# A change to a kernel

A Trainium2 kernel in raw Bass. Each change is traced through the code before it is run; then its result is given, and at the end why.

## The inputs

From the reference program:

~~~python
D_MODEL = 1024
BATCH = 1
SEQ = 512
DEPTH = 2
GRID_W = 64
CTX_LEN = 256
HEAD_DIM = 64
GQA_Q_HEADS = 8
GQA_KV_HEADS = 2
GQA_GROUP = GQA_Q_HEADS // GQA_KV_HEADS
DIFF_HEADS = 4
DIFF_V_DIM = 2 * HEAD_DIM
CONV_CH = 512
CONV_WIDTH = 31
D_FF = -(-8 * D_MODEL // (3 * 256)) * 256
Q_BLOCK = 128
ROPE_THETA = 10000.0
EPS = 1e-6
ATTN_SCALE = HEAD_DIM ** -0.5
GQA_Q_W = GQA_Q_HEADS * HEAD_DIM
GQA_KV_W = GQA_KV_HEADS * HEAD_DIM
DIFF_QK_W = DIFF_HEADS * 2 * HEAD_DIM
DIFF_V_W = DIFF_HEADS * DIFF_V_DIM
CONV_IN_W = 2 * CONV_CH
IN_WIDTHS = (GQA_Q_W, GQA_KV_W, GQA_KV_W, DIFF_QK_W, DIFF_QK_W, DIFF_V_W, CONV_IN_W)
D_IN = sum(IN_WIDTHS)
IN_OFFSETS = tuple(int(v) for v in np.cumsum(IN_WIDTHS)[:-1])
N_BRANCH = 3
kernel_name = "hybrid_gqa_diffattn_conformer_prefix_dit"
~~~

The reference program's inputs, by name, type and shape:

~~~text
x: float32 [1, 512, 1024]
c: float32 [1, 1024]
ctx: float32 [1, 256, 1024]
c_ctx: float32 [1024]
w_mod: float32 [2, 1024, 6144]
b_mod: float32 [2, 6144]
g_norm1: float32 [2, 1024]
w_in: float32 [2, 1024, 3328]
w_gate: float32 [2, 1024, 3072]
b_gate: float32 [2, 3072]
g_q_gqa: float32 [2, 64]
g_k_gqa: float32 [2, 64]
g_q_diff: float32 [2, 64]
g_k_diff: float32 [2, 64]
lambda_q1: float32 [2, 64]
lambda_k1: float32 [2, 64]
lambda_q2: float32 [2, 64]
lambda_k2: float32 [2, 64]
g_subln: float32 [2, 128]
w_dw: float32 [2, 31, 512]
b_dw: float32 [2, 512]
g_conv_ln: float32 [2, 512]
b_conv_ln: float32 [2, 512]
w_a: float32 [2, 512, 1024]
w_b: float32 [2, 512, 1024]
w_c: float32 [2, 512, 1024]
w_out: float32 [2, 1024, 1024]
g_norm2: float32 [2, 1024]
w_ffn_in: float32 [2, 1024, 5632]
w_ffn_out: float32 [2, 2816, 1024]
~~~

## The kernel

This version passes the check below. Parts that the changes do not touch are left out, as marked.

~~~python
from contextlib import ExitStack, contextmanager
import math
import numpy as np
import concourse.bass as bass
from concourse import mybir
F32 = mybir.dt.float32
F32R = mybir.dt.float32r
ALU = mybir.AluOpType
ACT = mybir.ActivationFunctionType
AX_X = mybir.AxisListType.X
P = 128
D = 1024
KC = D // P
DEPTH = 2
LAT, CTX = 512, 256
TOK = LAT + CTX
# ... lines 17 to 20 left out
CONV_CH, TAPS = 512, 31
CC = CONV_CH // P
PAD = TAPS // 2
TAPS4 = 8
UW = PAD + LAT + PAD + CTX + PAD + 1
D_FF = 2816
FC = D_FF // P
HEADS = 8
FILL = {
# ... lines 30 to 37 left out
GROUPS = [(0, 8), (8, 8), (16, 6)]
SLOTS, STAGES = 3, 2
EARLY = 4
AHEAD = [(1, 2, 3), (1, 2, 3, 4)]
LIGHT = [(0, 2), (0, 0), (0, 2), (5, 0)]
# ... lines 43 to 53 stand in the diff
V_BGATE = V_G + DEPTH * 2 * KC * 2
V_GQK = V_BGATE + DEPTH * 24
V_GSUB = V_GQK + DEPTH * 4
V_BDW = V_GSUB + DEPTH
V_GLN = V_BDW + DEPTH * CC
V_BLN = V_GLN + DEPTH * CC
V_LAM = V_BLN + DEPTH * CC
VECS = V_LAM + DEPTH * 4 * HEAD
# ... lines 62 to 66 left out
    def at(self, name, off=0):
        v = self.n.get(name, 0) + off
        for i, per in self.loops:
            if per.get(name):
                v = i * per[name] + v
        return v
# ... lines 73 to 84 left out
def merge_order(l):
    half = lambda q, here=True: [("mod", q, None)] if l == 0 and here else []
    mod = half(0) + half(1)
    order = [("gate", 0, j) for j in range(EARLY)]
    for b in range(2):
        for j in range(KC):
            here = b == 0 and j >= EARLY
            order += half(0, here) + ([("gate", b, j)] if b or j >= EARLY else [])
            order += half(1, here) + [("branch", b, j)]
    if l == 0:
        order += mod + [("gate", 2, 1)] + mod + [("gate", 2, 2)] + mod + [("gate", 2, 3)] + mod
    else:
        order += [("gate", 2, j) for j in AHEAD[l]]
    order += [("gate", 2, 0)]
    for j in range(KC):
# ... lines 100 to 107 stand in the diff
        w += [KC * P] * 26
# ... lines 109 to 117 stand in the diff
        return [(a, LAT - a, 0), (LAT, a + n - LAT, 1)]
    return [(a, n, 0 if a < LAT else 1)]
def build(nc, xT, vecs, consts, wdw, w_mod, w_in, w_gate, w_br, w_out, w_fi, w_fo, out):
    x_next = nc.dram_tensor("x_next", (P, KC, LAT), F32).ap()
    with ExitStack() as ctx:
        def sb(name, shape, dt):
            return ctx.enter_context(nc.sbuf_tensor(name, shape, dt))
        sems = {}
        def S(name):
            if name not in sems:
                sems[name] = ctx.enter_context(nc.semaphore("s_" + name))
            return sems[name]
# ... lines 130 to 133 left out
        WHI = sb("WHI", [P, SLOTS, KC * P], F32R)
        WLO = sb("WLO", [P, SLOTS, KC * P], F32R)
        STG = sb("STG", [P, STAGES, KC * P], F32)
        X = sb("X", [P, KC, TOK], F32)
        M = sb("M", [P, KC * TOK], F32)
        U = sb("U", [P, CC * UW], F32)
        G = sb("G", [P, TOK], F32)
        T = sb("T", [P, TOK], F32)
        R = sb("R", [P, TOK], F32)
        V = sb("V", [P, V_LAM], F32)
        K = sb("K", [P, CONSTS], F32)
        WDW = sb("WDW", [P, DEPTH, CC, 4 * TAPS4], F32)
        MOD = sb("MOD", [P, DEPTH, 6, KC, 2], F32)
        A = sb("A", [P, DEPTH, 2, KC, 2], F32)
        SCX = sb("SCX", [P, 4 * KC + P - 4], F32R)
# ... lines 149 to 154 stand in the diff
        RLN = sb("RLN", [P, 2], F32)
        v4 = lambda t, o, a, b: t[:, o:o + a * b].rearrange("p (a b) -> p a b", b=b)
        cat = lambda t, k, n=TOK: v4(t, k * n, 1, n)[:, 0, :]
        QB = RB[:, 0:4 * TOK].rearrange("p (b s t) -> p b s t", b=2, s=2)
        KB = RB[:, 4 * TOK:8 * TOK].rearrange("p (b s t) -> p b s t", b=2, s=2)
        VB = RB[:, 8 * TOK:12 * TOK].rearrange("p (b s k d) -> p b s k d", b=2, s=2, k=6)
        PT = RB[:, 12 * TOK:16 * TOK].rearrange("p (s k q) -> p s k q", s=2, k=6)
        PTS = [[PT[:, s] for s in range(2)],
               [v4(RB, o * TOK, 6, 256) for o in (6, 10)]]
# ... lines 164 to 166 left out
        MOD1 = MOD[:, :, :, :, :].rearrange("p l a k s -> p (l a k s)")
        MM = M[:, 0:KC * TOK].rearrange("p (k t) -> p k t", k=KC)
        PR = M[:, 0:4 * TOK].rearrange("p (n t) -> p n t", n=4)
        XG = M[:, 4 * TOK:6 * TOK].rearrange("p (n t) -> p n t", n=2)
        XS = M[:, 6 * TOK:8 * TOK].rearrange("p (n t) -> p n t", n=2)
        OSQ, ORS = T[:, 512:768], T[:, 0:512].rearrange("p (n q) -> p n q", n=2)
        MROW = [R[0:4, 64 + MOD_GROUP * i:64 + MOD_GROUP * (i + 1)] for i in range(2)]
        FROW = [G[0:2, 16 + 256 * i:16 + 256 * (i + 1)] for i in range(2)]
# ... lines 175 to 181 stand in the diff
        ps = lambda n, w: ctx.enter_context(nc.psum_tensor(n, [P, w], F32))
        acc = [ps("acc0", 512), ps("acc1", 512)]
        aux = [ps("aux0", 512), ps("aux1", 512)]
        sco = [ps("sco0", 1024), ps("sco1", 1024)]
# ... lines 186 to 207 left out
        def next_tiles(l, j):
            wide, slim = ranges(l, True), ranges(l, False)
# ... lines 210 to 213 left out
        def slot_ends(l, j):
            fill, done, out, total = FILL[l, kind_of(j)], 0, [], 0
            ends = [(name, r, r == len(rngs) - 1) for name, rngs in next_tiles(l, j) for r in range(len(rngs))]
            for n in fill:
                total += n
                out.append(ends[done:total // KC])
                done = total // KC
            assert done == len(ends) and total == KC * done
            return out
        def last_slots(l, j):
            return {name: s for s, ends in enumerate(slot_ends(l, j)) for name, _, last in ends if last}
        def glu_count(l, j):
            pieces = [len(stream_pieces(0, n_tok(k))) for k in range(DEPTH)]
# ... lines 227 to 234 stand in the diff
            return dict(tile=2, acc=2 * nr(l))
        def madds(l, b, j):
            return 1 + sum(2 * KC * nr(k) for k in range(l)) + ((b - 1) * KC + j + 1) * nr(l)
        def ahead_store(l, j, a, w):
            if l:
                return X[:, AHEAD[l].index(j), a:a + w]
            o = CC * XW + AHEAD[l].index(j) * n_tok(l) + a
# ... lines 242 to 246 left out
        def wait_read(eng, c, kind, *backs):
            for back in backs:
                b, n = c.pair(kind, -back)
                eng.wait_ge(S(f"{kind}_free{b}"), n + 2)
# ... lines 251 to 273 left out
        at = {}
# ... lines 275 to 278 left out
        def _(sp):
            c = Counts(banks)
            def tile(src, n):
                t = c.at("tile")
                s = t % STAGES
                for h, (a, w) in enumerate(halves(n)):
                    if t >= STAGES:
                        sp.wait_ge(S("w_split"), 2 * (t - STAGES) + h + 1)
                        if h == 0 and tile_width[t - STAGES] < tile_width[t]:
# ... lines 288 to 293 stand in the diff
            sp.dma_start(V[:, :], vecs[:, 0:V_LAM]).then_inc(S("vecs"), 16)
            sp.dma_start(LAMS, vecs[:, V_LAM:VECS]).then_inc(S("lams"), 16)
            sp.dma_start(K[:, K_ONES:CONSTS], consts[:, K_ONES:CONSTS]).then_inc(S("consts"), 16)
            first_groups(0)
            sp.dma_start(X[:, :, :], xT).then_inc(S("x"), 16)
            for i in range(1, MOD_FIRST // 2):
                first_groups(i)
            mods = 2 * MOD_FIRST
            for l in range(DEPTH):
                for t in [0, 2, 1, 3, *range(4, 10)]:
                    tile(w_in[l, t], KC * P)
                    if l and t == 3:
                        sp.wait_ge(S("x_done"), l)
                        sp.dma_start(x_next, X[:, :, 0:LAT]).then_inc(S("saved"), 16)
                    if l == 0 and t == 2:
                        sp.dma_start(K[:, 0:K_ONES], consts[:, 0:K_ONES]).then_inc(S("angles"), 16)
                        sp.dma_start(WDW[:, :, :, 0:TAPS], wdw).then_inc(S("wdw"), 16)
# ... lines 311 to 313 left out
                for kind, b, j in merge_order(l):
# ... lines 315 to 321 left out
                    if kind == "branch" and (b, j) == (2, KC - 1):
                        sp.wait_ge(S("madd"), madds(l, 2, AHEAD[l][-1]))
                        sp.wait_ge(S("c_split"), CC * (l + 1))
                        if l:
                            sp.wait_ge(S("saved"), 16)
                for j in c.repeat(sp, 4, per_out(l)):
# ... lines 328 to 330 left out
                    if l == 0:
                        sp.dma_start(X[:, ks, :], xT[:, ks, :]).then_inc(S(f"x_back{j}"), 16)
                    else:
                        sp.dma_start(X[:, ks, 0:LAT], x_next[:, ks, :]).then_inc(S(f"x_back{j}"), 16)
# ... lines 335 to 349 stand in the diff
            sp.wait_ge(S("stored"), 16 * KC)
        @block.gpsimd
        def _(pool):
            c = Counts(banks)
            def split(n):
                t = c.at("tile")
                s, g = t % SLOTS, t % STAGES
                for h, (a, w) in enumerate(halves(n)):
                    pool.wait_ge(S("w_hi"), 2 * t + h + 1)
                    nc.gpsimd.tensor_tensor(WLO[:, s, a:a + w], STG[:, g, a:a + w], WHI[:, s, a:a + w].bitcast(F32),
                                            ALU.subtract).then_inc(S("w_split"), 1)
                c.step("tile")
            nc.gpsimd.memset(EC[:, 0:1], EPS).then_inc(S("ec"), 1)
            nc.gpsimd.memset(EC[:, 1:2], HEAD * EPS).then_inc(S("ec"), 1)
            nc.gpsimd.memset(EC[:, 2:3], 0.0).then_inc(S("ec"), 1)
            nc.gpsimd.memset(WDW[:, :, :, TAPS:4 * TAPS4], 0.0).then_inc(S("wdw_zero"), 1)
            nc.gpsimd.memset(SCX[:, :].bitcast(F32), 0.0).then_inc(S("scx_zero"), 1)
            nc.gpsimd.memset(T[:, :], 0.0).then_inc(S("t_zero"), 1)
# ... lines 368 to 375 stand in the diff
                    for s in range(2):
# ... lines 377 to 390 stand in the diff
            c = Counts(banks)
            mod_halves = Counts(banks)
# ... lines 393 to 401 left out
            def close_acc(mm, b):
                mm.then_inc(S("acc_full"), 1)
# ... lines 404 to 412 left out
            def close_aux(mm):
                mm.then_inc(S("aux_full"), 1)
# ... lines 415 to 417 left out
            def wait_free(kind, *uses):
                for u in uses:
                    b, n = banks[kind][u]
                    pe.wait_ge(S(f"{kind}_free{b}"), n + 2)
# ... lines 422 to 427 left out
            def tile(kn, moving, rngs, ready=None, between=None, name=None, where=None, gate=False):
                s = c.at("tile") % SLOTS
                where = where or (len(rngs) - 1, kn // 2)
                for n, (a, w) in enumerate(rngs):
                    dst = open_aux() if gate else open_acc()
                    for k in range(kn):
                        if n == 0 and k in (0, kn // 2):
                            wait_half(k // (kn // 2))
                        if ready and n == 0:
                            pe.wait_ge(S(ready[0]), ready[1] + k + 1)
                        if between and (n, k) == where:
                            between()
                        mm = product(dst[:, 0:w], WHI[:, s, k * P:(k + 1) * P], WLO[:, s, k * P:(k + 1) * P],
                                     moving(0, k)[:, a:a + w], moving(1, k)[:, a:a + w], k == 0, k == kn - 1)
                    at[name, n] = c.at("aux" if gate else "acc")
                    if gate:
                        close_aux(mm)
                    else:
                        close_acc(mm, acc.index(dst))
                tile_end.append(("aux_full", c.at("aux")) if gate else ("acc_full", c.at("acc") + 1))
                c.step("tile")
            def tile_pair(rngs, others, ready, name, other, sem="h_ready", lag=0):
# ... lines 450 to 452 left out
                for step in range(KC + lag):
                    for n, k in enumerate((step, step - lag)):
# ... lines 455 to 461 left out
                        for i, (dst, (a, w)) in enumerate(zip(odsts, others) if n else zip(dsts, rngs)):
                            mm = product(dst[:, 0:w], WHI[:, s, k * P:(k + 1) * P], WLO[:, s, k * P:(k + 1) * P],
# ... lines 464 to 473 left out
            def normed(s, k):
                return H[:, s, k, :]
            def mid(s, k):
# ... lines 477 to 479 left out
            def branch_tile(l, b, j, between=None):
                tile(CC, lambda s, k: PAIR[:, HOME[4 * (b % 2) + k], s, :], ranges(l, False), name=(l, b, j, "br"),
                     ready=("bsplit", 8 * l + 4 * b) if b < 2 else ("c_split", CC * l), between=between)
            def mod_groups(l, k):
                for _ in range(k if l == 0 else 0):
                    mod_half(0)
                    mod_half(1)
            def turn_pending():
                while c.at("turn") < c.at("mod"):
                    turn_mod()
# ... lines 490 to 496 left out
            def tile_chunks(name, rngs):
                s = c.at("tile") % SLOTS
                for n, (a, w) in enumerate(rngs):
                    dst = open_acc()
                    for k in range(KC):
                        if n == 0 and k in (0, KC // 2):
                            wait_half(k // (KC // 2))
                        mm = product(dst[:, 0:w], WHI[:, s, k * P:(k + 1) * P], WLO[:, s, k * P:(k + 1) * P],
# ... lines 505 to 512 left out
            def mod_half(q):
                g = c.at("mod")
                if q == 0 and g >= 2:
                    pe.wait_ge(S("mod_row"), g)
                s = c.at("tile") % SLOTS
                row = 512 * (g % 2)
                for k in range(4):
                    if k % 2 == 0:
                        wait_half(k // 2)
                    for w in (WHI, WLO):
                        mm = nc.tensor.matmul(sco[0][:, row:row + MOD_GROUP], SCX[:, 4 * (4 * q + k):4 * (4 * q + k) + P],
                                              w[:, s, k * MOD_GROUP:(k + 1) * MOD_GROUP],
                                              start=(q == k == 0 and w is WHI), stop=(q == 1 and k == 3 and w is WLO))
                mm.then_inc(S("mod_full"), 1)
                mod_halves.step("mod")
                tile_end.append(("mod_full", mod_halves.at("mod") + 1))
                c.step("tile")
                c.step("mod", q)
            def turn_mod():
                g = c.at("turn")
                c.step("turn")
                pe.wait_ge(S("mod_row"), g + 2)
                pe.wait_ge(S("mod_sum"), g + 1)
                pe.sem_inc(S("pe_turn"), 1)
# ... lines 537 to 542 stand in the diff
                    at[name, i] = c.at("aux")
                    close_aux(nc.tensor.matmul(open_aux()[:, 0:w], BLOCK, XS[:, p, a:a + w], start=True, stop=True))
            def turn_v(name, uses):
# ... lines 546 to 552 left out
            def scores(l, g, j, q, k0):
# ... lines 554 to 557 left out
                for a, w, o in ([(0, LAT, 0), (LAT, CTX, LAT)] if k0 == 0 else [(LAT, CTX, 0)]):
                    for n, (x, y) in enumerate(((0, 0), (0, 1), (1, 0))):
                        for m in range(2):
                            h = slice(m * HEAD, m * HEAD + HEAD)
                            mm = nc.tensor.matmul(sco[m][:, o:o + w], QB[h, j % 2, x, q:q + P], KB[h, kv, y, a:a + w],
                                                  start=n == 0, stop=n == 2)
                            if n == 2 and (k0 or a):
                                mm.then_inc(S(f"scored{m}"), 1)
# ... lines 566 to 576 left out
            def weigh(name, j, g, k0, turned):
                kv = kv_buffer(j)
                wait_free("aux", *turned)
                dst = open_acc()
                for k in range(k0, 6):
                    mm = product(dst[:, 0:256], VB[:, kv, 0, k, :], VB[:, kv, 1, k, :],
# ... lines 583 to 589 left out
            def attention(l):
# ... lines 591 to 596 left out
                def slot(j, s):
                    for _ in range(FILL[l, kind_of(j + 1)][s]):
# ... lines 599 to 603 left out
                    if s == ends["q"] + 1:
                        head_sums(0, n, (l, j + 1, "qs"), uses("q"))
                    if j + 1 >= 4 and s == ends["k"] + 1:
# ... lines 607 to 612 stand in the diff
                        chunks = project(j + 1)
                    after = items[g + 1] if g + 1 < len(items) else None
                    if after:
# ... lines 616 to 657 left out
            def first_rows(n):
# ... lines 659 to 661 left out
                for k in range(KC):
                    mm = nc.tensor.matmul(sco[0][0:2, 512 * (n % 2):512 * (n % 2) + MOD_GROUP], SC[:, k, :],
                                          FIRST[:, 2 * n + k // 4, k % 4 * MOD_GROUP:(k % 4 + 1) * MOD_GROUP],
                                          start=k == 0, stop=k == KC - 1)
                mm.then_inc(S("f_full"), 1)
# ... lines 667 to 681 left out
                for m in {1: (0, 1), 3: (2, 3), 6: (4, 5), 7: (6, 7)}.get(n, ()):
                    first_turn(m)
# ... lines 684 to 690 stand in the diff
                if paired(l, 0):
                    tile_pair(wide, slim, 2 * KC * l, (l, 0, "k"), (l, 0, "q"))
                    tile(KC, normed, wide, name=(l, 0, "v"), where=(0, KC // 2),
                         between=lambda: head_sums(1, TOK, (l, 0, "ks"), uses("k", wide)))
                    head_sums(0, n, (l, 0, "qs"), uses("q", slim), "aux")
                else:
                    tile(KC, normed, wide, ready=("h_ready", 2 * KC * l), name=(l, 0, "k"))
                    tile(KC, normed, slim, name=(l, 0, "q"), between=lambda: head_sums(1, TOK, (l, 0, "ks"), uses("k", wide)))
                    tile(KC, normed, wide, name=(l, 0, "v"), between=lambda: head_sums(0, n, (l, 0, "qs"), uses("q", slim)))
                tile(KC, normed, slim, name=(l, 0, "a"), between=lambda: turn_v((l, 0, "vt"), uses("v", wide)))
# ... lines 701 to 738 left out
                turn_pending()
                at["merged", l] = dict(c.n)
                tile_pair(slim, slim, KC * l, (l, "out", 0), (l, "out", 1), "msplit", 3)
                for _ in range(2, KC):
                    tile(KC, normed, slim)
                norm(l, 1, n)
                for g, (k0, m) in enumerate(GROUPS):
# ... lines 746 to 766 stand in the diff
            split = Counts(banks)
            def wait_acc():
# ... lines 769 to 779 left out
            def hi():
                t = split.at("tile")
                if t == len(tile_width):
                    return
                s, g, n = t % SLOTS, t % STAGES, tile_width[t]
                if t >= SLOTS:
                    name, value = tile_end[t - SLOTS]
                    act.wait_ge(S(name), value)
                for h, (a, w) in enumerate(halves(n)):
                    act.wait_ge(S(f"w_load{g}_{h}"), t // STAGES * 16 + 16)
                    nc.scalar.activation(WHI[:, s, a:a + w], STG[:, g, a:a + w], ACT.Copy).then_inc(S("w_hi"), 1)
                split.step("tile")
            def fn(dst, src, f, sem=None, **kw):
# ... lines 793 to 804 left out
            def evac_norm(l, p, use, a, w, g, kind="acc"):
                b = take(use) if kind == "acc" else take_aux(use)
                src = (acc if kind == "acc" else aux)[b][:, 0:w]
                gain = V_GQK + 4 * l + g
                fn(XG[:, p, a:a + w], src, ACT.Identity, scale=V[:, gain:gain + 1], bias=EC[:, 2:3], sem="xgw")
                fn(XS[:, p, a:a + w], src, ACT.Square, sem=f"{kind}_free{b}")
            def norm_factor(name, n, is_q):
# ... lines 812 to 814 left out
                for i, (a, w) in enumerate(halves(n)):
                    u = at[name, i]
                    b = take_aux(u)
                    fn(R[:, a:a + w], aux[b][:, 0:w], ACT.Ln, scale=1.0 if is_q else 1.0 / HEAD,
                       bias=EC[:, 1:2] if is_q else EC[:, 0:1], sem=f"aux_free{b}")
# ... lines 820 to 874 left out
            def conv_bias(l, ch):
                if l == 0:
                    act.wait_ge(S("bsplit"), min(ch + 2, 4) + (ch == 3))
                fn(XC(l, ch), like(l, COS) if l else U[:, 0:conv_width(l)], ACT.Identity, scale=EC[:, 2:3],
                   bias=V[:, V_BDW + CC * l + ch:V_BDW + CC * l + ch + 1], sem="cbias")
            def attention(l):
                items = attention_items(l)
                n = n_tok(l)
                def slot(j, s):
# ... lines 884 to 896 left out
                    gain = 0 if j < 4 else 2
# ... lines 898 to 969 left out
            def mod_row():
                g = c.at("mod")
                if g >= 2:
                    act.wait_ge(S("mod_turned"), g)
                act.wait_ge(S("mod_full"), c.at("modt", 2) + 1)
                fn(MROW[g % 2], sco[0][0:4, 512 * (g % 2):512 * (g % 2) + MOD_GROUP], ACT.Copy, sem="mod_row")
                c.step("mod")
                c.step("modt", 2)
# ... lines 978 to 980 left out
            def square_out(l, j, n):
                for i in range(nr(l)):
                    kind = "aux" if j else "acc"
# ... lines 984 to 1077 left out
            act.sem_inc(S("mod_row"), 1)
# ... lines 1079 to 1101 left out
            for l in range(DEPTH):
                wide, slim = ranges(l, True), ranges(l, False)
# ... lines 1104 to 1128 left out
                for b in range(2):
                    for j in range(KC):
                        mods = l == 0 and b == 0 and j >= EARLY
# ... lines 1132 to 1149 left out
                slim = ranges(l, False)
# ... lines 1151 to 1215 left out
                for j in range(KC):
                    hi()
# ... lines 1218 to 1221 left out
                    if j != 1:
                        c.step("acc", nr(l))
# ... lines 1224 to 1245 stand in the diff
                                act.wait_ge(S(f"aux_free{bb}"), m_ + 2)
                            else:
# ... lines 1248 to 1251 left out
                    squares = l < DEPTH - 1 and g == len(GROUPS) - 1
                    if squares:
# ... lines 1254 to 1263 stand in the diff
        @block.vector
        def _(dve):
            c = Counts(banks)
# ... lines 1267 to 1275 left out
            def tt(dst, a, b, op):
                return nc.vector.tensor_tensor(dst, a, b, op)
            def rope(p, uses, kind="acc"):
                for u in uses:
                    b, n = banks[kind][u]
                    dve.wait_ge(S(f"{kind}_free{b}"), n + 2)
# ... lines 1282 to 1284 left out
                tt(G[:, 0:LAT], G[:, 0:LAT], SIN, ALU.mult).then_inc(S("rope"), 1)
                tt(XG[:, p, 0:LAT], XG[:, p, 0:LAT], COS, ALU.mult).then_inc(S("rope"), 1)
                c.step("rope", 2)
                dve.wait_ge(S("rope"), c.at("rope"))
                tt(XG[:, p, 0:LAT], XG[:, p, 0:LAT], G[:, 0:LAT], ALU.add).then_inc(S("rope2"), 1)
                c.step("rope2")
            def normed(p, n):
# ... lines 1292 to 1294 left out
                tt(XG[:, p, 0:n], XG[:, p, 0:n], R[:, 0:n], ALU.mult).then_inc(S("y"), 1)
                c.step("y")
            def normed_lo(dst, p, n):
                c.step("qhi")
                dve.wait_ge(S("qhi"), c.at("qhi"))
                tt(dst[:, 1, 0:n], XG[:, p, 0:n], dst[:, 0, 0:n].bitcast(F32), ALU.subtract).then_inc(S("qk"), 1)
            def values_lo(name, kv):
                for i in range(2):
                    b, _ = banks["aux"][at[name, i]]
# ... lines 1304 to 1313 left out
            def turned_lo(name, dst, col, k0):
                for i in range(2 if k0 == 0 else 1):
                    b, _ = banks["aux"][at[name, i]]
# ... lines 1317 to 1359 left out
            def tap_order(l):
                head = sum(sum(t) for tiles in HEAD_TAPS[l].values() for t in tiles) if l else 0
                order = [divmod(i, TAPS) for i in range(head)]
# ... lines 1363 to 1441 left out
            def mod_group(g):
# ... lines 1443 to 1445 left out
                src = v4(sco[1], 0, 2, 4)
                bias = V[:, bass.ds(g * 4 + V_BMOD, 4)].rearrange("p (k s) -> p k s", s=2)
# ... lines 1448 to 1453 stand in the diff
                tt(MOD1[:, g * 4:g * 4 + 4], sco[1][:, 512 * (n % 2):512 * (n % 2) + 4], V[:, V_BMOD + g * 4:V_BMOD + g * 4 + 4],
                   ALU.add).then_inc(S("f_sum"), 1)
            def first_gain(i):
                ks = slice(2 * i, 2 * i + 2)
                dve.wait_ge(S("f_sum"), 2 * i + 2)
                nc.vector.scalar_tensor_tensor(A[:, 0, 0, ks, :], MOD[:, 0, SC1, ks, :], 1.0, v4(V, V_G, KC, 2)[:, ks, :],
                                               ALU.add, ALU.mult).then_inc(S("f_gain"), 1)
            def gained(l, k, j, n):
                for a, w, s in norm_parts(n):
# ... lines 1463 to 1465 left out
                    nc.vector.scalar_tensor_tensor(MM[:, j, a:a + w], X[:, j, a:a + w], A[:, l, k, j, s:s + 1], R[:, a:a + w],
                                                   ALU.mult, ALU.mult).then_inc(S("ngm"), 1)
            def gained_lo(l, k, j, n):
                pieces = norm_parts(n)
                for i, (a, w, s) in enumerate(pieces):
                    c.step("ngh")
                    dve.wait_ge(S("ngh"), c.at("ngh"))
                    sh = MOD[:, l, SH1 if k == 0 else SH2, j, s:s + 1]
                    nc.vector.scalar_tensor_tensor(H[:, 1, j, a:a + w], MM[:, j, a:a + w], sh, H[:, 0, j, a:a + w].bitcast(F32),
                                                   ALU.add, ALU.subtract).then_inc(S("h_ready" if i == len(pieces) - 1 else "h_part"), 1)
# ... lines 1476 to 1481 stand in the diff
                    c.step("mod_gain")
                    dve.wait_ge(S("mod_gain"), c.at("mod_gain"))
# ... lines 1484 to 1488 left out
                def lo(j):
                    c.step("nhi")
                    dve.wait_ge(S("nhi"), c.at("nhi"))
                    tt(H[:, 1, j, 0:n], MM[:, j, 0:n], H[:, 0, j, 0:n].bitcast(F32), ALU.subtract).then_inc(S("h_ready"), 1)
# ... lines 1493 to 1505 left out
                for j in range(1, KC):
                    tt(MM[:, j, 0:n], X[:, j, 0:n], R[:, 0:n], ALU.mult).then_inc(S("ntm"), 1)
# ... lines 1508 to 1518 left out
            def residual(l, j, rngs, part, paired=False):
                for i, (a, w) in enumerate(rngs):
# ... lines 1521 to 1526 left out
                    kind, src = ("aux", aux[b]) if paired else ("acc", acc[b])
                    ps_ = stream_pieces(a, w)
                    for k, (s, m, st) in enumerate(ps_):
                        nc.vector.scalar_tensor_tensor(
                            X[:, j, s:s + m], src[:, s - a:s - a + m], MOD[:, l, part, j, st:st + 1],
                            X[:, j, s:s + m], ALU.mult, ALU.add).then_inc(S(f"{kind}_free{b}" if k == len(ps_) - 1 else "xpart"), 1)
# ... lines 1533 to 1542 left out
            tt(SCX4[:, :, 2:4], SC[:, :, :], SCX4[:, :, 0:2].bitcast(F32), ALU.subtract).then_inc(S("scx"), 1)
            for l in range(DEPTH):
                for m in range(2):
                    o = (l * 4 + m * 2) * HEAD
                    tt(G[:, 512 + (2 * l + m) * HEAD:512 + (2 * l + m + 1) * HEAD], LAMS[:, o:o + HEAD], LAMS[:, o + HEAD:o + 2 * HEAD], ALU.mult).then_inc(S("lam_mul"), 1)
            dve.wait_ge(S("lam_mul"), 4)
            for i in range(4):
                nc.vector.tensor_reduce(LM[:, i:i + 1], G[:, 512 + i * HEAD:512 + (i + 1) * HEAD], AX_X, ALU.add).then_inc(S("lam"), 1)
            dve.wait_ge(S("lam_exp"), 1)
            for l in range(DEPTH):
                init = 0.8 - 0.6 * math.exp(-0.3 * l)
                tt(LM[:, 12 + l:13 + l], LM[:, 9 + 2 * l:10 + 2 * l], LM[:, 8 + 2 * l:9 + 2 * l], ALU.subtract).then_inc(S("lam_sub"), 1)
                dve.wait_ge(S("lam_sub"), l + 1)
                nc.vector.tensor_scalar(NEGLAM[:, l:l + 1], LM[:, 12 + l:13 + l], -init, None, ALU.add).then_inc(S("lam_neg"), 1)
                nc.vector.tensor_scalar(GS[:, l:l + 1], V[:, V_GSUB + l:V_GSUB + l + 1], 1.0 - init, None, ALU.mult).then_inc(S("lam_neg"), 1)
            dve.wait_ge(S("lam_neg"), 4)
            dve.wait_ge(S("t_zero"), 1)
            for i in range(KC):
                c.step("nsq")
                dve.wait_ge(S("nsq"), c.at("nsq"))
                own("nadd", tt(T[:, :], T[:, :], MM[:, i, :], ALU.add))
            for i in range(2):
                first_sum(2 * i)
                first_sum(2 * i + 1)
                first_gain(i)
            for l in range(DEPTH):
# ... lines 1569 to 1574 stand in the diff
                    dve.wait_ge(S("wdw_zero"), 1)
                rope(1, [at[(l, 0, "k"), r] for r in range(len(wide))])
                normed(1, TOK)
                normed_lo(KB[:, 0, :, :], 1, TOK)
                rope(0, [at[(l, 0, "q"), r] for r in range(len(slim))], "aux" if paired(l, 0) else "acc")
                normed(0, n)
# ... lines 1581 to 1583 left out
                def merge(b, j):
                    for r, (a, w) in enumerate(slim):
# ... lines 1586 to 1598 left out
                        if b == 0:
                            tt(MM[:, j, a:a + w], gate, acc[bank][:, 0:w], ALU.mult).then_inc(S(f"acc_free{bank}"), 1)
                        else:
                            dve.wait_ge(S("madd"), c.at("madd") + 1)
                            tt(T[:, a:a + w], gate, acc[bank][:, 0:w], ALU.mult).then_inc(S(f"acc_free{bank}"), 1)
                            dve.wait_ge(S(f"acc_free{bank}"), before + 2)
                            tt(MM[:, j, a:a + w], MM[:, j, a:a + w], T[:, a:a + w], ALU.add).then_inc(S("madd"), 1)
                            c.step("madd")
                def mod_groups(upto):
                    while c.at("mod") < upto:
                        mod_group(MOD_FIRST + c.at("mod"))
                def merged_lo(k):
                    c.step("mhi")
                    dve.wait_ge(S("mhi"), c.at("mhi"))
                    tt(H[:, 1, k, 0:n], MM[:, k, 0:n], H[:, 0, k, 0:n].bitcast(F32), ALU.subtract).then_inc(S("msplit"), 1)
# ... lines 1614 to 1617 left out
                        mod_groups(at["turned", l, b, j])
# ... lines 1619 to 1624 left out
                tt(sum_, XC(l, 0), XC(l, 1), ALU.add).then_inc(S("lad"), 1)
                c.step("lad")
                for ch in (2, 3):
                    dve.wait_ge(S("lad"), c.at("lad"))
                    tt(sum_, sum_, XC(l, ch), ALU.add).then_inc(S("lad" if ch == 2 else "lsum"), 1)
                    if ch == 2:
                        c.step("lad")
                mod_groups(at["turned", l, "mean"])
                means = [banks["acc"][at["conv", l, 0, i]] for i in range(2)]
                for ch in range(CC):
                    for i, (a, w) in enumerate(conv_halves(l)):
# ... lines 1636 to 1640 left out
                        ins.then_inc(S(f"acc_free{b_}" if ch == CC - 1 else "lc0" if i == 0 else "lcen"), 1)
# ... lines 1642 to 1644 left out
                for ch in range(1, CC):
                    dve.wait_ge(S("lsq"), CC * l + ch + 1)
# ... lines 1647 to 1651 left out
                mod_groups(at["turned", l, "root"])
                dve.wait_ge(S("lrs"), l + 1)
                for ch in range(CC):
                    tt(XC(l, ch), XC(l, ch), like(l, U[:, UW:UW + w0]), ALU.mult).then_inc(S("lnx"), 1)
                for ch in range(CC):
                    for s, o, m in conv_pieces(0, n):
                        c.step("chi")
                        dve.wait_ge(S("chi"), c.at("chi"))
# ... lines 1660 to 1668 stand in the diff
                        for k in range(4):
                            merged_lo(k)
                    merge(2, j)
                mod_groups(at["merged", l]["turn"])
# ... lines 1673 to 1675 left out
                for j in range(KC):
                    dve.wait_ge(S(f"x_back{j // 2}"), 16 * (l + 1))
                    residual(l, j, slim, GT1, paired=j == 1)
                    if j:
                        add_square(j - 1, n)
                all_evacuated()
# ... lines 1682 to 1688 stand in the diff
                            if (g, f) == (0, 0):
                                b_, before = banks["acc"][at[(l, "up", 0), i]]
                                dve.wait_ge(S(f"acc_free{b_}"), before + 2)
                                u = at[(l, "up", 1), i]
# ... lines 1693 to 1695 left out
                                tt(T[:, a:a + w], G[:, a:a + w], aux[b_][:, 0:w], ALU.mult).then_inc(S(f"aux_free{b_}"), 1)
                            else:
# ... lines 1698 to 1700 left out
                                tt(T[:, a:a + w], G[:, a:a + w], acc[b_][:, 0:w], ALU.mult).then_inc(S(f"acc_free{b_}"), 1)
                            c.step("midh")
                            dve.wait_ge(S("midh"), c.at("midh"))
# ... lines 1704 to 1712 stand in the diff
                            for back in range(1, len(slim) + 1):
                                wait_read(dve, c, "acc", back)
# ... lines 1715 to 1717 left out
def kernel(**inputs):
# ... lines 1719 to 1728 left out
    order = cols(512) + cols(640)
# ... lines 1730 to 1738 left out
    w_mod = np.ascontiguousarray(a["w_mod"].reshape(DEPTH, 2, 4, P, MOD_GROUPS, MOD_GROUP).transpose(0, 4, 1, 3, 2, 5)
# ... lines 1740 to 1777 left out
~~~

## The check

Each version is built for the chip and then run in the instruction-level simulator with its race detector on. The run must end, and the outputs must be finite and agree with the reference within bounds. A version can fail by a data race, a semaphore race, a deadlock, NaN or inf, wrong values, a read of memory that it has not written, or a refusal by the build. The simulator fills memory that was never written with NaN and refuses most reads of bytes that still belong to an earlier tile.

## Change 1, to the kernel above

~~~diff
--- before.py
+++ after.py
@@ -43,11 +43,18 @@
 HEAD_TAPS = [{7: [(0, 0), (0, 0), (0, 0), (0, 3), (0, 6), (0, 6)]},
              {4: LIGHT, 5: LIGHT, 6: LIGHT, 7: [(0, 3), (0, 3), (0, 4), (0, 4)]}]
 MERGE_TAPS = [[3] * 4 + [9] + [8] * 11, [1] * 4 + [7] * 7 + [6] * 5]
-MOD_OUT = [8, 6, 0]
 MOD_GROUP = 256
 MOD_GROUPS = 6 * D // MOD_GROUP
 MOD_FIRST = 2 * D // MOD_GROUP
 SH1, SC1, GT1, SH2, SC2, GT2 = range(6)
+LATER = [(0, GT2), (1, SH1), (1, SC1), (1, GT1), (1, SH2), (1, SC2), (1, GT2)]
+STREAMS = [2, 2, 2, 1, 1, 1, 1]
+RAWS = len(LATER) * KC
+RAW_UP = [[0, 2, 2, 2, 2, 2, 2, 2], [2] * 8, [2] * 6]
+RAW_DOWN = [[1] * 8, [1] * 6 + [0, 0], [0] * 8]
+TURN_UP = {(0, 6): 0, (1, 2): 2, (1, 6): 3}
+TURN_DOWN = {(0, 4): 1}
+RAW_SLOTS = 3
 V_C = 0
 V_BMOD = V_C + KC * 2
 V_G = V_BMOD + DEPTH * 6 * KC * 2
@@ -100,8 +107,6 @@
         order += ([("gate", 2, j)] if j and j not in AHEAD[l] else []) + [("branch", 2, j)]
         order += mod if j and j not in AHEAD[l] else []
     return order
-def mod_out(l, g, j):
-    return l == 0 and j < MOD_OUT[g]
 def weight_tiles():
     w = []
     for l in range(DEPTH):
@@ -109,9 +114,7 @@
         w += [CC * P if kind == "branch" else KC * P for kind, _, _ in merge_order(l)]
         w += [KC * P] * KC
         for g, (_, n) in enumerate(GROUPS):
-            w += [KC * P] * ((4 * n - 2 * (g == 0)) if l == 0 else 2 * n)
-            for j in range(KC):
-                w += ([KC * P] if mod_out(l, g, j) else []) + [n * P]
+            w += [KC * P] * (2 * n) + [n * P] * KC
     return w
 def stream_pieces(a, n):
     if a < LAT < a + n:
@@ -149,6 +152,7 @@
         NEGLAM = sb("NEGLAM", [P, DEPTH], F32)
         GS = sb("GS", [P, DEPTH], F32)
         EC = sb("EC", [P, 4], F32)
+        SC = sb("SC", [P, KC, 2], F32)
         NM = sb("NM", [P, 4], F32)
         L = sb("L", [P, 4], F32)
         RL = sb("RL", [P, 4], F32)
@@ -175,7 +179,9 @@
         first = [g for i in range(MOD_FIRST // 2) for g in (i, i + MOD_FIRST // 2)]
         LAMS = U[:, 0:VECS - V_LAM]
         SCX4 = SCX[:, 0:4 * KC].rearrange("p (k s) -> p k s", s=4)
-        SC = v4(G, 0, KC, 2)
+        RAW = [M[:, D * i:D * (i + 1)] for i in range(RAW_SLOTS)]
+        GV = [[t[:, o + D * i:o + D * (i + 1)] for i in range(n)]
+              for (t, o), n in zip(((M, 3 * D), (U, 0), (M, 3 * D), (M, 5 * D), (U, 0), (U, D), (U, 2 * D)), STREAMS)]
         LM = R[:, 16:32]
         COS, SIN = K[:, K_COS:K_COS + LAT], K[:, K_SIN:K_SIN + LAT]
         ONES, BLOCK, IDENT = (K[:, o:o + P] for o in (K_ONES, K_BLOCK, K_ID))
@@ -227,8 +233,13 @@
             return 4 * sum(pieces[:l]) + max(0, j - 4) * pieces[l]
         def qk_count(l, j):
             return 13 * l + (2 + j if j < 4 else 5 + 2 * (j - 3))
-        def mod_here(l, g, f):
-            return l == 0 and (g or f) > 0
+        def raws(l, counts, g, i):
+            order = [(a, b) for a in range(len(GROUPS)) for b in [("up", f) for f in range(GROUPS[a][1])] + [("down", j) for j in range(KC)]]
+            table = {"up": RAW_UP, "down": RAW_DOWN}
+            done = sum(table[kind][a][b] for a, (kind, b) in order[:order.index((g, (counts, i)))])
+            return range(done, done + table[counts][g][i]) if l == 0 else range(0)
+        def turned_cols(n):
+            return sco[n % 2][:, 16 * n:16 * (n + 1)].rearrange("p (k s) -> p k s", s=2)
         def paired(l, j):
             return j == 0
         def per_out(l):
@@ -288,6 +299,16 @@
                             sp.wait_ge(S("w_split"), 2 * (t - STAGES) + 2)
                     sp.dma_start(STG[:, s, a:a + w], src[:, a:a + w]).then_inc(S(f"w_load{s}_{h}"), 16)
                 c.step("tile")
+            def raw(i):
+                n, k = divmod(i, KC)
+                l, part = LATER[n]
+                g = l * MOD_GROUPS + part * 4
+                if i < RAW_SLOTS:
+                    sp.wait_ge(S("h_ready"), 2 * KC)
+                else:
+                    sp.wait_ge(S("gv"), 2 * (i - RAW_SLOTS + 1))
+                src = w_mod[g:g + 4, k // 4, :, k % 4 * MOD_GROUP:(k % 4 + 1) * MOD_GROUP].rearrange("g p c -> p g c")
+                sp.dma_start(RAW[i % RAW_SLOTS].rearrange("p (g c) -> p g c", g=4), src).then_inc(S(f"raw{i % RAW_SLOTS}"), 16)
             def first_groups(i):
                 for n in (2 * i, 2 * i + 1):
                     sp.dma_start(FIRST[:, 2 * n:2 * n + 2, :], w_mod[first[n]].rearrange("q p d -> p q d")).then_inc(S(f"f_load{n}"), 16)
@@ -335,15 +356,13 @@
                 for g, (k0, n) in enumerate(GROUPS):
                     for f in range(n):
                         for s in range(2):
-                            if mod_here(l, g, f):
-                                tile(w_mod[mods // 2, s], KC * P)
-                                mods += 1
                             tile(w_fi[l, f * 2 + (2 * k0 + s)], KC * P)
+                        for i in raws(l, "up", g, f):
+                            raw(i)
                     for j in range(KC):
-                        if mod_out(l, g, j):
-                            tile(w_mod[mods // 2, j % 2], KC * P)
-                            mods += 1
                         tile(w_fo[l, j][:, k0 * P:(k0 + n) * P], n * P)
+                        for i in raws(l, "down", g, j):
+                            raw(i)
             for j in range(KC):
                 sp.wait_ge(S("x_out"), j + 1)
                 sp.dma_start(out[:, j, :], X[:, j, 0:LAT]).then_inc(S("stored"), 16)
@@ -368,8 +387,11 @@
             pool.wait_ge(S("lam_mul"), 4)
             nc.gpsimd.memset(U[:, :], 0.0).then_inc(S("u_zero"), 1)
             for l in range(DEPTH):
-                for _ in range(26):
+                for t in range(26):
                     split(KC * P)
+                    if l and t == 2:
+                        pool.wait_ge(S("col_full"), len(LATER))
+                        nc.gpsimd.memset(U[:, :], 0.0).then_inc(S("u_zero"), 1)
                 for kind, _, _ in merge_order(l):
                     split(CC * P if kind == "branch" else KC * P)
                 for _ in c.repeat(pool, 4, per_out(l)):
@@ -377,14 +399,9 @@
                         split(KC * P)
                 for g, (k0, n) in enumerate(GROUPS):
                     for f in range(n):
-                        if mod_here(l, g, f):
-                            split(KC * P)
-                            split(KC * P)
                         for s in range(2):
                             split(KC * P)
                     for j in range(KC):
-                        if mod_out(l, g, j):
-                            split(KC * P)
                         split(n * P)
         @block.tensor
         def _(pe):
@@ -537,6 +554,13 @@
                 for k in range(2):
                     t = nc.tensor.transpose(sco[1][:, 4 * k:4 * k + 4], MROW[g % 2][:, k * P:(k + 1) * P], IDENT[0:4, 0:4])
                 t.then_inc(S("mod_turned"), 1)
+            def turn_cols(n):
+                pe.wait_ge(S("gv"), 2 * KC * (n + 1))
+                for k in range(KC):
+                    for s in range(STREAMS[n]):
+                        mm = nc.tensor.matmul(turned_cols(n)[:, k, s:s + 1], GV[n][s][:, k * P:(k + 1) * P], ONES[:, 0:1],
+                                              start=True, stop=True)
+                mm.then_inc(S("col_full"), 1)
             def head_sums(p, n, name, uses, kind="acc"):
                 wait_free(kind, *uses)
                 for i, (a, w) in enumerate(halves(n)):
@@ -607,6 +631,8 @@
                         head_sums(1, TOK, (l, j + 1, "ks"), uses("k"))
                     if j + 1 >= 4 and s == ends["v"] + 1:
                         turn_v((l, j + 1, "vt"), uses("v"))
+                if l:
+                    pe.wait_ge(S("col_sum"), len(LATER))
                 scores(l, 0, *items[0][0:1], *items[0][2:4])
                 for g, (j, i, q, k0) in enumerate(items):
                     if i == 0:
@@ -684,7 +710,10 @@
             pe.wait_ge(S("scx"), 1)
             for l in range(DEPTH):
                 if l:
+                    turn_cols(4)
                     norm(l, 0, TOK)
+                    turn_cols(5)
+                    turn_cols(6)
                 wide, slim = ranges(l, True), ranges(l, False)
                 n = n_tok(l)
                 uses = lambda t, rngs: [at[(l, 0, t), r] for r in range(len(rngs))]
@@ -746,21 +775,17 @@
                     for f in range(m):
                         if (g, f) == (0, 0):
                             tile_pair(slim, slim, 2 * KC * l + KC, (l, "up", 0), (l, "up", 1))
-                            at["turned", l, "up", g, f] = c.at("turn")
                             continue
+                        if l == 0 and (g, f) in TURN_UP:
+                            if g == 0:
+                                pe.wait_ge(S("mod_sum"), 1 + c.at("turn"))
+                            turn_cols(TURN_UP[g, f])
                         for s in range(2):
-                            if mod_here(l, g, f):
-                                mod_half(s)
-                            tile(KC, normed, slim, between=turn_pending if s == 0 else None)
-                        at["turned", l, "up", g, f] = c.at("turn")
-                    if g == len(GROUPS) - 1:
-                        turn_pending()
+                            tile(KC, normed, slim)
                     for j in range(KC):
-                        if mod_out(l, g, j):
-                            mod_half(j % 2)
-                        tile(m, mid, slim, ready=("mid_chunks", 1 + FC * l + k0) if j % 2 == 0 else None,
-                             between=turn_pending if j % 2 == 0 else None)
-                        at["turned", l, "down", g, j] = c.at("turn")
+                        if l == 0 and (g, j) in TURN_DOWN:
+                            turn_cols(TURN_DOWN[g, j])
+                        tile(m, mid, slim, ready=("mid_chunks", 1 + FC * l + k0) if j == 0 else None)
         @block.scalar
         def _(act):
             c = Counts(banks)
@@ -1224,22 +1249,13 @@
                 norm(l, 1, n)
                 for g, (k0, m) in enumerate(GROUPS):
                     for f in range(m):
-                        mods = mod_here(l, g, f)
                         hi()
-                        if mods:
-                            hi()
                         for i, (a, w) in enumerate(slim):
                             bb, m_ = c.pair("acc", -1 if l else -2)
                             act.wait_ge(S(f"acc_free{bb}"), m_ + 2)
                             b_ = wait_acc()
                             fn(G[:, a:a + w], acc[b_][:, 0:w], ACT.Silu, sem=f"acc_free{b_}")
-                            if mods and i == 0:
-                                hi()
-                        if mods:
-                            hi()
-                            mod_row()
-                        else:
-                            hi()
+                        hi()
                         for i, (a, w) in enumerate(slim):
                             if (g, f) == (0, 0):
                                 bb, m_ = banks["aux"][at[(l, "up", 1), i]]
@@ -1254,10 +1270,9 @@
                         exp_set()
                     for j in range(KC):
                         hi()
-                        if mod_out(l, g, j):
-                            hi()
-                            if j % 2:
-                                mod_row()
+                        if squares and j == 1:
+                            act.wait_ge(S("gv"), 2 * RAWS)
+                            act.wait_ge(S("col_full"), 4)
                         if squares and j:
                             square(l, j - 1, TOK)
                         c.step("acc", nr(l))
@@ -1448,6 +1463,28 @@
                 tt(dst, src[:, :, 0:2], bias, ALU.add).then_inc(S("mod_part"), 1)
                 dve.wait_ge(S("mod_part"), c.at("mod"))
                 tt(dst, src[:, :, 2:4], dst, ALU.add).then_inc(S("mod_sum"), 1)
+            def weigh_raw(i):
+                n, k = divmod(i, KC)
+                dve.wait_ge(S(f"raw{i % RAW_SLOTS}"), 16 * (i // RAW_SLOTS) + 16)
+                if k == 0 and n in (2, 4):
+                    dve.wait_ge(S("col_full"), n - 1 if n == 2 else 2)
+                w = RAW[i % RAW_SLOTS]
+                for u in range(2):
+                    if STREAMS[n] == 2:
+                        src, dst, gain = w, GV[n][u], SC[:, k, u:u + 1]
+                    else:
+                        src, dst, gain = w[:, 512 * u:512 * (u + 1)], GV[n][0][:, 512 * u:512 * (u + 1)], SC[:, k, 0:1]
+                    if k == 0:
+                        nc.vector.tensor_scalar(dst, src, gain, None, ALU.mult).then_inc(S("gv"), 1)
+                    else:
+                        dve.wait_ge(S("gv"), 2 * (i - 1) + u + 1)
+                        nc.vector.scalar_tensor_tensor(dst, src, gain, dst, ALU.mult, ALU.add).then_inc(S("gv"), 1)
+            def col_sum(n):
+                l, part = LATER[n]
+                dve.wait_ge(S("col_full"), n + 1)
+                dst = MOD[:, l, part, :, 0:STREAMS[n]]
+                bias = V[:, V_BMOD:V_G].rearrange("p (l a k s) -> p l a k s", l=DEPTH, a=6, s=2)[:, l, part, :, 0:STREAMS[n]]
+                tt(dst, turned_cols(n)[:, :, 0:STREAMS[n]], bias, ALU.add).then_inc(S("col_sum"), 1)
             def first_sum(n):
                 g = first[n]
                 dve.wait_ge(S("f_turned"), n + 1)
@@ -1476,6 +1513,8 @@
             def norm(l, k, n):
                 if (l, k) != (0, 0):
                     dve.wait_ge(S("mod_sum"), c.at("mod") + 1)
+                    if l:
+                        dve.wait_ge(S("col_sum"), 7 if k else 3)
                     nc.vector.scalar_tensor_tensor(
                         A[:, l, k, :, :], MOD[:, l, SC1 if k == 0 else SC2, :, :], 1.0,
                         v4(V, V_G + (2 * l + k) * KC * 2, KC, 2), ALU.add, ALU.mult).then_inc(S("mod_gain"), 1)
@@ -1569,6 +1608,9 @@
                 wide, slim = ranges(l, True), ranges(l, False)
                 n = n_tok(l)
                 norm(l, 0, TOK)
+                if l:
+                    for i in (4, 5, 6):
+                        col_sum(i)
                 if l == 0:
                     dve.wait_ge(S("angles"), 16)
                     dve.wait_ge(S("wdw"), 16)
@@ -1660,9 +1702,6 @@
                         last = s + m == n
                         tt(like(l, PAIR[:, HOME[ch], 1, s:s + m]), XC_piece(l, ch, o, m),
                            like(l, PAIR[:, HOME[ch], 0, s:s + m]).bitcast(F32), ALU.subtract).then_inc(S("c_split" if last else "clo"), 1)
-                if l == 0:
-                    dve.wait_ge(S("c_split"), CC * (l + 1))
-                    nc.vector.memset(U[:, :], 0.0).then_inc(S("u_zero"), 1)
                 for j in range(KC):
                     mod_groups(at["turned", l, 2, j])
                     if j == KC - 1:
@@ -1682,7 +1721,6 @@
                 norm(l, 1, n)
                 for g, (k0, m) in enumerate(GROUPS):
                     for f in range(m):
-                        mod_groups(at["turned", l, "up", g, f])
                         c.step("acc", nr(l))
                         for i, (a, w) in enumerate(slim):
                             name = "mid_chunks" if i == len(slim) - 1 else "mid_half"
@@ -1704,9 +1742,18 @@
                             ins = tt(BR[:, 1, f, a:a + w], T[:, a:a + w], BR[:, 0, f, a:a + w].bitcast(F32), ALU.subtract)
                             ins.then_inc(S(name), 1)
                             c.step(name)
+                        for i in raws(l, "up", g, f):
+                            weigh_raw(i)
+                        if l == 0 and (g, f) in TURN_UP:
+                            col_sum(TURN_UP[g, f])
+                    if g == 0:
+                        dve.wait_ge(S("col_sum"), 7 if l else 1)
                     for j in range(KC):
-                        mod_groups(at["turned", l, "down", g, j])
+                        if l == 0 and (g, j) in TURN_DOWN:
+                            col_sum(TURN_DOWN[g, j])
                         residual(l, j, slim, GT2)
+                        for i in raws(l, "down", g, j):
+                            weigh_raw(i)
                         if j and l < DEPTH - 1 and g == len(GROUPS) - 1:
                             add_square(j - 1, TOK)
                         if l == DEPTH - 1 and g == len(GROUPS) - 1:
~~~

### Trace

1. Hunks in order.
- Constants: `MOD_OUT` goes; `LATER` (7 parts), `STREAMS`, `RAWS` = 56, `RAW_UP`/`RAW_DOWN`, `TURN_UP`/`TURN_DOWN`, `RAW_SLOTS` = 3 arrive.
- `weight_tiles`: feed-forward modulation tiles go.
- New `SC` [P, KC, 2] F32 replaces a view of G; `RAW` and `GV` are views of M and U.
- Helpers `raws`, `turned_cols` (columns of `sco`).
- SP: `raw(i)` DMAs on `raw0..2`, after up and down tiles.
- Pool: splits removed, and the U memset moves here after split t == 2 of layer 1.
- PE: `turn_cols`, waits on `col_sum`, removed `mod_half`, `ready` only at j == 0.
- ACT: `mod_row` removed, waits on `gv`, `col_full` before `square`.
- DVE: `weigh_raw`, `col_sum`, waits in `norm`, U memset removed.

2. Do the raw counts match RAWS? `RAW_UP`: 14 + 16 + 12 = 42. `RAW_DOWN`: 8 + 6 + 0 = 14. The total is 56 = 7 × 8. Groups are 8, 8 and 6 wide, as are the `RAW_UP` lists. Cumulative: g0 up ends at 14, g0 down at 22, g1 up at 38, g1 down at 44, g2 up at 56. `raws(l, counts, g, i)` indexes `(g, (counts, i))` in tuples `(a, ("up", f))`, so the lookup succeeds.

3. Is each column turn issued after its part can finish? Part n ends after raw 8n+7.
- (0,6) turns n = 0 and needs raws 0 to 7, `gv` 16. DVE weighs raws up through f = 4 (f = 1..4 give 8). PE at f = 6 needs DVE past f = 4, whose inputs are earlier PE tiles. Satisfied.
- (0, down 4) turns n = 1, raws 8 to 15. After up: 14; down 0 and 1 give raws 14 and 15. Satisfied.
- (1,2) turns n = 2, raws to 23: after down g0: 22; up f = 0 gives 22, 23. Satisfied.
- (1,6) turns n = 3, raws to 31: f = 4 gives 30, 31. Satisfied.
- n = 4 is raws 32 to 39: up f = 7 ends at 37, down 0 and 1 give 38 and 39.
- n = 5 is 40 to 47, n = 6 is 48 to 55; turned at the layer 1 start.

4. Is the GT2 part ready? LATER[0] is (0, GT2); `col_sum(0)` runs on DVE after up f = 6, and `dve.wait_ge(S("col_sum"), 1)` precedes the residuals at g == 0. For layer 1, parts 1 to 6 must come: `col_sum(1)` at down 4, 2 at (1,2), 3 at (1,6), 4..6 after layer 1's first norm. That norm waits `col_sum` ≥ 3, and SH1, SC1 are n = 1, 2, so the first three suffice. GT1 is 3, done in layer 0. STREAMS 1 for n ≥ 3: does layer 1 use GT1, SH2, SC2, GT2 for stream 1? n_tok(1) for those is LAT only, as `x_next` and `X[:, ks, 0:LAT]` show. But `norm(1,1)` computes `A[:, l, k, :, :]` from `MOD[:, l, SC2, :, :]`, both streams. Is stream 1 of (1, SC2) ever written? `col_sum` writes `MOD[:, l, part, :, 0:STREAMS[n]]`, only stream 0 there.

5. Who else writes `MOD[:, 1, SC2, :, 1]`? `mod_group(MOD_FIRST + c.at("mod"))` covers groups from 8 on. Groups per part are 1024/256 = 4, so 24 per layer. Before the change the merge halves of layer 0 and the feed-forward halves carried them. Merge: `half` entries give 12 groups for GT1, SH2, SC2 of layer 0 (parts 2..4, groups 8 to 19, with `mods` starting at 2*MOD_FIRST). LATER begins at GT2 of layer 0, consistent with all layer 1 groups leaving the path. So nothing printed writes stream 1 of (1, SC2). A memset of MOD would be in an omitted line; the printed Pool memsets list EC, WDW, SCX, T, U, with no MOD, though lines 368 onward are shown and other DVE lines are hidden.

6. The read itself: in `norm`, `nc.vector.scalar_tensor_tensor(A[:, l, k, :, :], MOD[:, l, SC1 if k == 0 else SC2, :, :], 1.0, v4(V, ...), ALU.add, ALU.mult)`. For (1,1) the operand is [P, 8, 2], eight of the sixteen elements per partition unwritten. MOD is `sb("MOD", [P, DEPTH, 6, KC, 2], F32)`, raw SBUF, so those bytes hold NaN under the check. One consumer, `gained`, uses `A[:, l, k, j, s:s+1]` with s from `norm_parts(n)`; for n = 512 only s = 0. Whether the NaN is flagged then depends on the check: it lists "NaN or inf" and "a read of memory that it has not written". The `norm` diff hunk keeps this line untouched, and the hidden lines are 1484 onward, so no alternative seems to apply to k = 1.

7. Could another omitted piece write them? Line 1448–1450 is the tail of `mod_group`, whose DVE end is shown; `dst` is indexed by g. Loops `mod_groups(at["turned", ...])` run only up to what PE turned, and PE turns only `mod` groups from `mod_half`. Merge order on layer 0: count halves. `half(0)` and `half(1)` appear for b == 0, j = 4..7, which is 4 groups; `mod` lists 4 + those with j in `range(KC)` not in AHEAD and nonzero, j = 4..7, 4 more: 12 groups. 8 + 12 = 20, exactly through SC2 of layer 0. `mod_groups` calls in `attention` or elsewhere could exist only if tiles exist; w_in streams 26 tiles, fully used by projections. So none reaches layer 1.

8. Other places. `RAW` slots occupy M[0:3072], `GV` M to 5D and U. M has 6144 columns; `(M, 5*D)` ends at 6144. U must hold 3D = 3072: UW is 15+512+15+256+15+1 = 814, ×4 = 3256. Fits. In U, GV[1] uses 0 and D; GV[4], GV[5], GV[6] use U 0, D, 2D: n = 5's write at U D against the turn of n = 1: `k == 0 and n in (2, 4)` makes DVE wait `col_full` ≥ 2 at n = 4, which is earlier. GV[3] sits at M 5D, but GV[2] uses 3D and 4D, and GV[0] the same 3D, 4D; n = 2 waits `col_full` ≥ 1. Disjoint otherwise.

9. Does M hold live data in the feed-forward? MM is norm scratch; `raw` waits `h_ready` ≥ 16, all of layer 0's second H split, so M is read out. `square` at g2 writes MM: ACT waits `gv` 112 and `col_full` 4 at j == 1. Order closes. `turn_cols(4)` on layer 1 reads U, not M.

10. PSUM: `turned_cols(n)` sits in `sco[n % 2]` columns 16n.., and n = 0 waits `mod_sum`. Even n shares `sco[0]` bank 0 between PE's turn 2 and DVE's `col_sum(0)`; `turn_cols(2)` needs `gv` 48, whose raws follow `col_sum(0)` on DVE's queue, and DVE's waits before GT2 complete it. For n = 4: after `gv` 80, past `col_sum(2)`. n = 6 then writes `sco[0]` while `col_sum(4)` may read it: PE runs `turn_cols(4)`, `norm`, `turn_cols(5)`, `turn_cols(6)`, and DVE runs `col_sum(4)` after its norm. Nothing printed orders PE's `turn_cols(6)` against the read of `turned_cols(4)`: `gv` 112 is already met. Does DVE hold? `col_sum(4)` waits `col_full` ≥ 5, met by PE before norm, so it may read `sco[0]` columns 64.. as PE writes columns 96.. of the same 2 KiB bank. The Trainium skill states a TensorE write against a VectorE read in one bank and quadrant raises a collision even at disjoint columns.

11. Test the timing. DVE executes `col_sum(4)` after its own norm tail, which produces the last `h_ready`; PE's `norm` only needs the sum matmul done before `turn_cols(5)`, `turn_cols(6)`. So PE's turns run early, while DVE still has its norm passes to do; the overlap need not occur in time, yet no semaphore forbids it. DVE's norm does need PE's statistics, but that orders DVE after norm, not after the turn of 6. A detector that goes by ordering on whole banks would report it; one that goes by bytes sees disjoint columns 64–79 and 96–111.

12. Pool memset of U waits `col_full` ≥ 7, so PE's reads are finished. Pool waits after t == 2's split; PE reaches those turns with no need of tile 3. No cycle. `scores` waits `col_sum` 7 before reusing `sco`.

13. Weighing: the count of certain events comes first. The unwritten stream 1 of (1, SC2) is read on every schedule at layer 1's second norm, unless a hidden line fills MOD. The bank pair in step 10 comes earlier in program order, but is only possible. The forecast is that the simulator flags that read as NaN, the fill the check describes for never-written memory.

Verdict before the run: it produces NaN or inf (chance of passing: 17 in 100).

### Result

The version failed with a data race.

~~~text
PsumBankConflict: PSUM bank conflict (core 0): DVE READ(sco0) and the earlier PE WRITE(sco0) both use PSUM bank 4, partitions 0-31, and nothing orders them: the earlier instruction is PE instruction #8306 and engine DVE is only synchronized with PE instructions through #8290.
Prior Instruction I-12582 :  PE Matmult out=[dt.float32@sco0_set+110:[[1024, 128], [1, 1]]] in=[dt.float32@K_set+1024:[[1408, 128], [1, 1]], dt.float32@U_set+2944:[[3256, 128], [1, 128]]] start_tensor_calc=True stop_tensor_calc=True tile_size=(128, 128) tile_position=(0, 0)  update:S[s_col_full]++1
Current Instruction I-25330 : DVE TensorTensor wait:S[s_col_full]>=5 out=[dt.float32@MOD_set+144:[[192, 128], [2, 8]]] in=[dt.float32@sco0_set+64:[[1024, 128], [2, 8]], dt.float32@V_set+160:[[354, 128], [2, 8]]] op=AluOpType.add  update:S[s_col_sum]++1
~~~

## Trying a fix

Step 10: PE #8306 writes `sco0` column 110, the last of `turn_cols(6)`; `col_sum(4)` reads from column 64 of bank 4, synchronized only through #8290. `turn_cols(6)` must wait for five `col_sum` increments. Step 6's unwritten stream 1 of (1, `SC2`) is mended too.

~~~diff
--- before.py
+++ after.py
@@ -714,4 +714,5 @@
                     norm(l, 0, TOK)
                     turn_cols(5)
+                    pe.wait_ge(S("col_sum"), 5)
                     turn_cols(6)
                 wide, slim = ranges(l, True), ranges(l, False)
@@ -1516,7 +1517,8 @@
                     if l:
                         dve.wait_ge(S("col_sum"), 7 if k else 3)
+                    ns = 1 if l and k else 2
                     nc.vector.scalar_tensor_tensor(
-                        A[:, l, k, :, :], MOD[:, l, SC1 if k == 0 else SC2, :, :], 1.0,
-                        v4(V, V_G + (2 * l + k) * KC * 2, KC, 2), ALU.add, ALU.mult).then_inc(S("mod_gain"), 1)
+                        A[:, l, k, :, 0:ns], MOD[:, l, SC1 if k == 0 else SC2, :, 0:ns], 1.0,
+                        v4(V, V_G + (2 * l + k) * KC * 2, KC, 2)[:, :, 0:ns], ALU.add, ALU.mult).then_inc(S("mod_gain"), 1)
                     c.step("mod_gain")
                     dve.wait_ge(S("mod_gain"), c.at("mod_gain"))
~~~

The fifth `col_sum` increment comes from `col_sum(4)`, so the read of bank 4 ends before `turn_cols(6)` writes there. DVE gets to it after a norm whose sums PE has already issued, and `turn_cols(4)` is done, so no cycle shows. The gain of the second norm in layer 1 now reads only the written stream. The left-out waits on `u_zero` and the conflicts later in layer 1, which the first run never reached, remain the risk. Chance of passing: 77 in 100.

The patched version passed the check.

The run confirms that one wait for five `col_sum` increments orders the pair and closes no cycle. The patch cures the fault, with no chip run, and gives up any overlap of `turn_cols(6)`, and of the layer 1 projections behind it in PE's queue, with DVE's first norm of layer 1. Placing part 6 in the second bank of `sco[0]` would be another place to mend. The `ns` hunk was not tested alone, and that stream 1 is unwritten rests partly on left-out lines.

## Why change 1 failed

The deciding rule is the Trainium skill's PSUM page: two engines must be kept apart per bank and quadrant, disjoint columns included.

Before the change, `turn_mod` waited with `pe.wait_ge(S("mod_sum"), g + 1)` before it wrote. `turn_cols` waits only on `gv`, met in layer 0.

A chip raises a collision only if the accesses overlap. PE probably runs well ahead while DVE finishes its norm, so whether a chip run would be hit is unclear (not run).

The trace in hindsight. Step 10 found the exact pair: "Nothing printed orders PE's `turn_cols(6)` against the read of `turned_cols(4)`". Steps 11 and 13 then discounted it. Step 11 offered that a detector "that goes by bytes sees disjoint columns", although step 10 had just cited the bank rule at disjoint columns. Step 13 called the conflict "only possible". The missing order holds on every schedule, and only the overlap in time depends on one.

Step 13 also conceded that the pair comes earlier in program order. It precedes the layer 1 `norm(l, 1, n)` whose read of `MOD` was forecast as the failure. The failing run did not reach that read, and the patched version reads only stream 0 there, so neither run settles the suspicion.

Step 10 also closed `turn_cols(4)` against `col_sum(2)` on the `gv` wait and DVE queue order. Both runs bear that out: no conflict was raised on that pair.

To carry over. When small results for several turns share one PSUM bank and quadrant, check that each later PE write is ordered, by a wait of its own or through a chain of others, after the other engine's earlier read there, whatever columns are used. A missing wait counts as a race even where timing makes overlap unlikely.
